# A change to a kernel

A Trainium2 kernel in raw Bass. Each change is traced through the code before it is run; then its result is given, and at the end why.

## The inputs

From the reference program:

~~~python
D_MODEL = 1024
BATCH = 1
SEQ = 256
DEPTH = 2
MLA_HEADS = 8
QK_NOPE_DIM = 64
QK_ROPE_DIM = 32
QK_HEAD_DIM = QK_NOPE_DIM + QK_ROPE_DIM
V_HEAD_DIM = 64
Q_LORA_RANK = 384
KV_LORA_RANK = 256
ROPE_THETA = 10000.0
Q_BLOCK = 128
RWKV_HEAD_DIM = 64
RWKV_HEADS = 4
RWKV_WIDTH = RWKV_HEADS * RWKV_HEAD_DIM
DECAY_LORA = 64
AAA_LORA = 64
GATE_LORA = 128
MV_LORA = 32
GN_EPS = 64e-5
CONV_WIDTH = 256
CONV_K = 3
D_FF = 4 * D_MODEL
N_BRANCH = 3
NORM_EPS = 1e-6
GATE_COLS = N_BRANCH * D_MODEL
MLA_COLS = Q_LORA_RANK + KV_LORA_RANK + QK_ROPE_DIM
RWKV_COLS = 3 * RWKV_WIDTH + DECAY_LORA + AAA_LORA + GATE_LORA
CONV_COLS = 3 * CONV_WIDTH
IN_COLS = GATE_COLS + MLA_COLS + RWKV_COLS + CONV_COLS
DEPTH_2 = 4
N_MIXERS = 4
N_CONV_LAYERS = (DEPTH_2 + 3) // 4
N_HGRN_LAYERS = (DEPTH_2 + 2) // 4
N_MLSTM_LAYERS = (DEPTH_2 + 1) // 4
N_SB_LAYERS = DEPTH_2 // 4
D_FF_2 = 2816
FFN_CONV = 3
CONV_WIDTH_2 = 31
HGRN_EXPAND = 128
HGRN_HEADS = D_MODEL // HGRN_EXPAND
def setup_inputs(seed=0):
    out = dict(first_inputs(seed))
    for name, value in second_inputs(seed + 1).items():
        if name != "x":
            out[name + "_2"] = value
    return out
def setup_inputs(seed=0):
    import zlib
    import numpy as np
    out = dict(_drawn_inputs(seed))
    spreads = {}
    factors = {'mla_q_a_norm': 8.0,
     'mla_kv_a_norm': 4.709,
     'mla_q_norm': 7.91,
     'mla_k_norm': 8.0,
     'rwkv_w2': 4.899,
     'rwkv_a0': 3.551,
     'rwkv_k_k': 3.542,
     'rwkv_k_a': 2.685,
     'rwkv_ln_w': 3.17,
     'rwkv_ln_b': 7.543,
     'rwkv_v_mu': 3.002,
     'rwkv_v0': 6.682,
     'ffn_conv_b_2': 6.168,
     'cc_b_pw1_2': 8.0,
     'cc_dw_b_2': 8.0,
     'cc_ln_g_2': 8.0,
     'cc_ln_b_2': 25.398,
     'cc_b_pw2_2': 8.0,
     'hg_lb_logits_2': 8.0,
     'hg_norm_g_2': 8.0,
     'ml_conv_b_2': 8.0,
     'ml_w_gates_2': 7.732,
     'ml_norm_g_2': 7.789,
     'ml_skip_2': 8.0}
    for name, (base, spread) in spreads.items():
        noise = np.random.default_rng([zlib.crc32(name.encode()), seed]).standard_normal(out[name].shape)
        drawn = base * np.exp(spread * noise) if base else spread * noise
        out[name] = jnp.asarray(drawn.astype(out[name].dtype))
    for name, factor in factors.items():
        out[name] = (out[name] * factor).astype(out[name].dtype)
    return out
~~~

## The kernel

This version passes the check below. Parts that the changes do not touch are left out, as marked.

~~~python
from contextlib import ExitStack, contextmanager
import numpy as np
import concourse.bass as bass
from concourse import mybir
F32 = mybir.dt.float32
I32 = mybir.dt.int32
F32R = mybir.dt.float32r
ALU = mybir.AluOpType
ACT = mybir.ActivationFunctionType
AX = mybir.AxisListType
P = 128
T = 256
NT = T // P
D = 1024
KD = D // P
L1 = 2
H_MLA, D_NOPE, D_ROPE, D_V = 8, 64, 32, 64
D_QK = D_NOPE + D_ROPE
R_Q, R_KV = 384, 256
H_RW, D_RW = 4, 64
W_RW = H_RW * D_RW
N_PAIRS = H_RW // 2
DECAY_SCALE = float(np.exp(-0.5))
R_DECAY, R_AAA, R_GATE, R_MV = 64, 64, 128, 32
# ... lines 25 to 30 left out
RMS_EPS = 1e-6
# ... lines 32 to 35 left out
KF = F2 // P
TAPS_CC, TAPS_FFN, TAPS_ML = 31, 3, 4
H_HG, C_HG = 8, 32
I_ML, H_ML, D_ML = 2 * D, 4, 512
K_ML = I_ML // P
H_SB, D_SB = 16, 64
ALPHA = (2.0 * L2) ** 0.25
UNIT = 2048
RING = 6
PIECE = 1024
CHUNK = 1024
CHUNKS = 4
TOGETHER = 4
RAW = ("w2", "a2", "v2", "g2")
ML_LAG = 5
GATE_ROWS = 32
# ... lines 52 to 57 stand in the diff
PI2_MID = float(np.float32(round((TWO_PI - PI2_HI) * 2**21) / 2**21))
PI2_LO = float(np.float32(TWO_PI - PI2_HI - PI2_MID))
PI = float(np.nextafter(np.float32(np.pi), np.float32(0)))
BIG = 3.0e38
NEG = -1.0e30
# ... lines 63 to 65 left out
class Block:
    def __init__(self, array, lead, rows, cols, diagonal=False, pad=0, k=0):
        self.pad, self.low, self.raw, self.together = pad, 0, False, 0
        self.array, self.lead, self.rows, self.cols, self.diagonal = array, lead, rows, cols, diagonal
# ... lines 70 to 73 left out
        self.side = False
# ... lines 75 to 77 left out
        lead, self.which = divmod(number, 6)
        super().__init__("ada_w_2", (lead,), (0, P), [(0, UNIT)])
        self.width, self.side, self.ends_unit, self.number, self.quarter = UNIT, True, True, number, quarter
# ... lines 81 to 85 left out
def with_sides(blocks, numbers):
    late = 3 * KD if blocks[1].k == 0 else 0
    out, window = list(blocks), (len(blocks) - late) / max(1, len(numbers))
    for n, number in reversed(list(enumerate(numbers))):
        for quarter in reversed(range(4)):
            at = late + int(window * n + max(KD * P // blocks[0].width, 0.16 * window) * quarter)
            side = SideUnit(number, quarter)
# ... lines 93 to 112 left out
def by_rounds(blocks, together=1):
# ... lines 114 to 117 left out
    first = sorted((b for b in blocks if b.tile < together), key=lambda b: (b.k, b.tile))
    first[0].starts = True
# ... lines 120 to 123 left out
def tiles(start, count, width=P):
# ... lines 125 to 213 left out
        self.index, self.order, self.unit, self.at, self.width, self.end = index, order, first.unit, first.at, 0, None
        self.first = first
# ... lines 216 to 235 left out
        self.n, self.at, self.parts = 0, {}, []
    def add(self, name, array, index, n, rows=P):
        self.at[name] = (self.n, n)
        self.parts.append((array, index, n, rows, self.n))
        self.n += n
def parameter_columns():
# ... lines 242 to 258 left out
    for i in range(L2):
        for j in range(2):
            c.add(("post_g", i, j), "post_ln_g_2", (i, j), KD)
            c.add(("post_b", i, j), "post_ln_b_2", (i, j), KD)
# ... lines 263 to 269 stand in the diff
    c.add("b_pw2", "cc_b_pw2_2", (0,), KD)
    c.add("lb", "hg_lb_logits_2", (), L2 * KD)
    c.add("hg_norm", "hg_norm_g_2", (0,), 1)
    c.add("ml_w", "ml_conv_w_2", (0,), TAPS_ML * K_ML)
# ... lines 274 to 283 left out
def shape_constants():
    i = np.arange(P)
    p, f = i[:, None], i[None, :]
    parts = {
        "ones": np.ones((P, P)),
        **{("eps", e): np.full((P, 1), e) for e in (RMS_EPS, LN_EPS, GN_EPS)},
        "freq": np.zeros((P, 1)),
# ... lines 291 to 296 stand in the diff
        "incl": np.concatenate([p <= f, np.ones((P, P)), p <= f], 1),
        "strict": p < f,
        "strict_add": np.concatenate([np.where(p < f, 0.0, NEG), np.zeros((P, P))], 1),
        "from_here": p >= f,
# ... lines 301 to 306 left out
    half = D_ROPE // 2
    for k in range(half):
        parts["freq"][[D_NOPE + k, D_NOPE + half + k, D_QK + half + k], 0] = np.float32(ROPE_THETA ** (-(k * 2.0 / D_ROPE)))
# ... lines 310 to 314 left out
    at, n = {}, 0
    for name, a in parts.items():
        at[name] = (n, a.shape[1])
        n += a.shape[1]
    return at, np.concatenate([np.asarray(a, np.float32) for a in parts.values()], 1)
class Chip:
    def __init__(self, nc, ctx, stream, out, groups, columns, constants, n_units):
        self.out = out
        self.nc, self.stream, self.groups, self.columns, self.constants = nc, stream, groups, columns, constants
        self.n_units = n_units
        def sb(name, n, dt=F32):
            return ctx.enter_context(nc.sbuf_tensor(name, [P, n], dt))
        self.rounded_tensors = {}
        def begin_at_multiple_of(edge, rest=0):
# ... lines 329 to 342 left out
        self.cols = sb("cols", columns.n)
# ... lines 344 to 352 left out
        self.psum = ctx.enter_context(nc.psum_tensor("psum", [P, 8 * BANK], F32))
        self.semaphores = Semaphores(nc, ctx)
        self.out_written = ctx.enter_context(nc.semaphore("out_written"))
        self.loaded = [ctx.enter_context(nc.semaphore(f"unit_loaded_{i}")) for i in range(RING)]
        self.weights = Weights(self, ctx)
    def col(self, name, k=0, n=1, rows=P):
        at, count = self.columns.at[name]
        assert k + n <= count
        return self.cols[0:rows, at + k:at + k + n]
    def con(self, name, rows=P, cols=None):
        at, n = self.constants[name]
        return self.const[0:rows, at:at + (cols or n)]
    def bank(self, i, n=BANK, rows=P, at=0):
        return self.psum[0:rows, i * BANK + at:i * BANK + at + n]
    def place(self, at, *dims, rows=P):
        n = int(np.prod(dims))
        assert at + n <= ARENA, (at, dims)
        ap = self.arena[0:rows, at:at + n]
        if len(dims) == 2:
            ap = ap.rearrange("p (a b) -> p a b", b=dims[1])
        elif len(dims) == 3:
            ap = ap.rearrange("p (a b c) -> p a b c", b=dims[1], c=dims[2])
        return ap
    def rounded(self, ap):
        pitch, parts = self.rounded_tensors[ap.tensor.name]
        row, col = divmod(ap.offset, pitch)
# ... lines 379 to 387 left out
    def load_unit(self, sp, u):
        slot = u % RING
        sp.dma_start(self.ring[:, slot * UNIT:(slot + 1) * UNIT], self.stream[u]).then_inc(self.loaded[slot], 16)
    def weight(self, b):
        at = (b.unit % RING) * UNIT + b.at
# ... lines 393 to 395 left out
class Weights:
    def __init__(self, chip, ctx):
        self.chip = chip
        self.chunks, self.splits = cut_chunks(chip.groups)
        signal = lambda name: ctx.enter_context(chip.nc.semaphore(name))
        self.upper_ready, self.lower_ready, self.used = signal("upper_ready"), signal("lower_ready"), signal("chunks_used")
        self.pieces_taken = signal("pieces_taken")
        self.uppers = self.lowers = 0
        self.between = lambda dve, c: None
# ... lines 405 to 413 left out
    def refill(self, sp, blocks):
        chip, per = self.chip, UNIT // PIECE
        ended = [(b.unit, self.pieces_taken, (b.number * 4 + b.quarter + 1) * per) if b.side
                 else (b.unit, self.used, b.chunk.index + 1) for b in blocks if b.ends_unit]
        for unit, signal, count in sorted(ended, key=lambda e: e[0]):
            if unit + RING < chip.n_units:
                sp.wait_ge(signal, count)
                chip.load_unit(sp, unit + RING)
    def place(self, c):
        at, to = (c.unit % RING) * UNIT + c.at, (c.order % CHUNKS) * CHUNK
        return self.chip.ring[:, at:at + c.width], self.chip.upper[:, to:to + c.width]
    def parts(self, b):
        at = (b.chunk.order % CHUNKS) * CHUNK + b.at - b.chunk.at
# ... lines 427 to 434 left out
    def act(self, act, reached, limit=None):
        while self.due(self.uppers, reached) and (limit is None or self.uppers < limit):
            c = self.splits[self.uppers]
            self.chip.wait_loaded(act, c.unit)
            if self.uppers >= CHUNKS:
                act.wait_ge(self.used, self.splits[self.uppers - CHUNKS].index + 1)
# ... lines 441 to 443 left out
    def dve(self, dve, reached, limit=None):
        while self.due(self.lowers, reached) and (limit is None or self.lowers < limit):
            c = self.splits[self.lowers]
            dve.wait_ge(self.upper_ready, c.order + 1)
# ... lines 448 to 453 left out
    def take_pieces(self, dve, order):
        chip = self.chip
        for side, j, (m, _, place) in self.pieces.get(order, ()):
            if j == 0:
                chip.wait_loaded(dve, side.unit)
# ... lines 459 to 470 left out
class Stage:
    def __init__(self, block, semaphores, busy):
        self.block, self.free, self.taken, self.busy = block, list(semaphores), [], {s.num for s in busy}
    def signals(self, *names):
        for _ in names:
            self.taken.append(self.free.pop(0))
            assert self.taken[-1].num not in self.busy
        return self.taken[len(self.taken) - len(names):]
@contextmanager
def fused(chip):
    sems = chip.semaphores
    other = sems.last
    st = Stage(None, sems.all if sems.turn == 0 else sems.all[::-1], other)
    sems.turn = 1 - sems.turn
    with chip.nc.Block(no_gpsimd_drain=True) as st.block:
# ... lines 486 to 490 left out
    sems.last = st.taken
# ... lines 492 to 498 left out
    def __call__(self, ins, done=None):
# ... lines 500 to 503 left out
def spread(ap, *dims):
    for _ in dims:
        ap = ap.unsqueeze(len(ap.shape))
    return ap.broadcast_to(list(ap.shape[:len(ap.shape) - len(dims)]) + list(dims))
def over(ap, n):
    ap = ap.unsqueeze(1)
    return ap.broadcast_to([ap.shape[0], n] + list(ap.shape[2:]))
class Steps(dict):
    def __init__(self, st, **given):
        super().__init__(**given)
        self.st = st
    def __missing__(self, name):
# ... lines 516 to 522 stand in the diff
    steps = (blocks[-1].tile + 1) // per
    most, low = {1: (4, 4), 2: (4, 0), 3: (2, 0)}[per]
    depth = depth or most
    free = free or st.signals("banks_free")[0]
    ends = [max(b.chunk.index for b in blocks if b.tile // per == i) for i in range(steps)]
    def banks(i):
        return [chip.bank(low + (i % depth) * per + j, T) for j in range(per)]
    def through(i):
# ... lines 531 to 537 stand in the diff
        w.dve(dve, ends[step] - 1)
    together = [b for b in blocks if b.tile < TOGETHER] if isinstance(x_ready, tuple) else []
    def open_step(pe, group):
        upper_ready, lower_ready = x_ready
        k = group[0].k
        pe.wait_ge(upper_ready, k + 1)
        for b in group:
            if b is b.chunk.first:
                pe.wait_ge(w.lower_ready, b.chunk.order + 1)
            if k == 0 and b.tile % per == 0 and entry:
                entry(pe, b.tile // per)
            upper, lower = w.parts(b)
            out = banks(b.tile // per)[b.tile % per][0:b.width]
# ... lines 551 to 560 left out
    def _(pe):
        for k in range(nk if together else 0):
            open_step(pe, [b for b in together if b.k == k])
        for n, b in enumerate(blocks):
            if n < len(together):
                continue
            step = b.tile // per
# ... lines 568 to 571 left out
            if n == 0 or blocks[n - 1].chunk is not b.chunk:
                if split:
                    pe.wait_ge(w.lower_ready, b.chunk.order + 1)
                if not split and (n == 0 or blocks[n - 1].unit != b.unit):
                    chip.wait_loaded(pe, b.unit)
            if b.k == 0 and b.tile % per == 0:
                if step >= depth:
                    pe.wait_ge(free, step - depth + 1)
                elif entry:
                    entry(pe, step)
            if x_ready is not None and b.tile == 0:
                pe.wait_ge(x_ready, b.k + 1)
# ... lines 584 to 626 left out
def root_of(chip, act, rstd, var, eps, root_ready):
    act.activation(rstd, var, ACT.Ln, bias=chip.con(("eps", eps))).then_inc(root_ready, 1)
    act.wait_ge(root_ready, 1)
    act.activation(rstd, rstd, ACT.Exp, scale=-0.5).then_inc(root_ready, 1)
def add_and_norm(chip, st, name, nk, x, gain, h, x_ready=None, entry=None):
# ... lines 632 to 635 left out
    squared, summed, whole_ready, upper_ready, lower_ready, var_ready, root_ready = st.signals(
        "squared", "summed", "whole_ready", "x_upper_ready", "x_lower_ready", "var_ready", "root_ready")
    upper, lower = h
    def sums(pe):
        ones = chip.con("ones")
        pe.wait_ge(summed, KD - 3)
        pe.matmul(chip.bank(2, T), ones, total, start=True, stop=False)
        for k in (KD - 2, KD - 1):
            pe.wait_ge(squared, k + 1)
            ins = pe.matmul(chip.bank(2, T), ones, squares[:, k, :], start=False, stop=(k == KD - 1))
        ins.then_inc(var_ready, 1)
# ... lines 647 to 708 left out
    project(chip, st, name, nk, epilogue, x=x, x_ready=x_ready, entry=entry, after=sums if gain else None)
# ... lines 710 to 727 left out
def first_norm(chip, st, gain, h, loaded):
# ... lines 729 to 732 left out
    squared, whole_ready, upper_ready, lower_ready, var_ready, root_ready, dve_chain, angles_ready, zeros_ready = st.signals(
# ... lines 734 to 805 left out
    shifted, exps_ready, cosines_ready, dve_chain = st.signals("shifted", "exps_ready", "cosines_ready", "bounds_chain")
# ... lines 807 to 840 left out
        project(chip, st, name, nk, store_with_act(dst), rhs=rhs)
# ... lines 842 to 850 left out
def mla_latents(chip, st, l, x_ready, opening=None):
# ... lines 852 to 893 left out
        lower_ready = st.signals("pe_squared", "table_ready", "pe_ready", "var_ready", "turned_ready", "root_ready",
                                 "whole_ready", "latent_upper_ready", "latent_lower_ready")
# ... lines 896 to 899 left out
        ones = chip.con("ones")
# ... lines 901 to 913 left out
        act.activation(rstd, chip.bank(0), ACT.Ln, bias=chip.con(("eps", RMS_EPS))).then_inc(root_ready, 1)
        act.wait_ge(root_ready, 1)
        act.activation(rstd, rstd, ACT.Exp, scale=-0.5).then_inc(root_ready, 1)
# ... lines 917 to 960 left out
    factor, top, shift, total = (chip.small[:, at:at + 16] for at in (0, 16, 32, 80))
# ... lines 962 to 1197 left out
    pair = lambda at: chip.place(WORK + at, N_PAIRS, T)
# ... lines 1199 to 1206 left out
    inv, inv_t, half, below = (square(WORK + 12544 + 1024 * n) for n in range(4))
    v_tok, b_tok, k_tok = (chip.place(WORK + at, N_PAIRS * NT, P) for at in (16640, 17152, 2048))
    work, sa = (chip.place(WORK + 11520 + 256 * n, H_RW, D_RW) for n in range(2))
    state = chip.place(WORK + 11008, N_PAIRS, D_RW)
# ... lines 1211 to 1216 left out
    col = lambda name, p: chip.col((name, l), p)
    factor, ref = chip.small[:, 32:34], chip.small[:, 40:44]
    rest, rest_v = chip.small[:, 64:72], chip.small[0:R_MV, 72:73]
# ... lines 1220 to 1239 left out
        pool.tensor_copy(inv, over(chip.con("ident"), 2 * N_PAIRS * NT)).then_inc(identity_ready, 1)
        pool.tensor_copy(inv_t, over(chip.con("ident"), 2 * N_PAIRS * NT)).then_inc(identity_ready, 1)
# ... lines 1242 to 1282 left out
    made = {name: chip.groups[name, l][-1].chunk.index + 1 for name, _, _ in loras}
# ... lines 1284 to 1289 left out
        for name, x, bank in loras:
# ... lines 1291 to 1301 left out
        for name, dst, bias, bank in [("w2", sw, "w0", 0), ("a2", a, "a0", 1)] + [("v2", share, "v0", 2)] * l:
# ... lines 1303 to 1384 left out
        pe.matmul(chip.bank(1), heads, flat(tmp), start=True, stop=True).then_inc(norms_summed, 1)
# ... lines 1386 to 1402 left out
    tap = lambda n, j: chip.col(("conv_w", l), 2 * n + j)
# ... lines 1404 to 1445 left out
        for b, part in enumerate(halves_of):
# ... lines 1447 to 1453 left out
        pe.matmul(chip.bank(7), heads, flat(tmp2), start=True, stop=True).then_inc(bonus_summed, 1)
# ... lines 1455 to 1527 left out
        for part in halves_of:
            take_below(0, part)
        dve.wait_ge(identity_ready, 2)
        for b, part in enumerate(halves_of):
# ... lines 1532 to 1536 left out
        for b, part in enumerate(halves_of):
# ... lines 1538 to 1565 left out
    y_ready, mean_ready, centred, squared, var_ready, root_ready, whole_ready, upper_ready, lower_ready = st.signals(
        "y_ready", "mean_ready", "centred", "squared", "var_ready", "root_ready", "whole_ready", "y_upper_ready",
        "y_lower_ready")
# ... lines 1569 to 1612 left out
        pe.matmul(chip.bank(1), heads, flat(y), start=True, stop=True).then_inc(mean_ready, 1)
        conv(pe, KD)
        pe.wait_ge(squared, 1)
        pe.matmul(chip.bank(2), heads, flat(y), start=True, stop=True).then_inc(var_ready, 1)
# ... lines 1617 to 1623 left out
        def taps(j):
            dve.wait_ge(pads_cleared, 1)
            dve.wait_ge(x_taken, j + 1)
            dve.tensor_scalar(z[:, j, :], u[:, j, 2:T + 2], tap(2, j), None, ALU.mult).then_inc(tapped, 1)
            for n in (1, 0):
                dve.wait_ge(tapped, 3 * j + 2 - n)
                dve.scalar_tensor_tensor(z[:, j, :], u[:, j, n:n + T], tap(n, j), z[:, j, :], ALU.mult,
                                         ALU.add).then_inc(tapped, 1)
# ... lines 1632 to 1670 left out
        act.activation(y, y_centred, ACT.Square, scale=1.0 / 8).then_inc(squared, 1)
# ... lines 1672 to 1676 left out
        act.activation(flat(rstd), chip.bank(2), ACT.Ln, bias=chip.con(("eps", GN_EPS))).then_inc(root_ready, 1)
        act.wait_ge(root_ready, 1)
        act.activation(rstd, rstd, ACT.Exp, scale=-0.5).then_inc(root_ready, 1)
# ... lines 1680 to 1727 left out
    whole_ready, upper_ready, lower_ready = st.signals("whole_ready", "merged_upper_ready", "merged_ready")
# ... lines 1729 to 1772 left out
    x_ready = add_and_norm(chip, st, ("w_out", l), KD, chip.split(merged_upper, merged),
                           lambda k: chip.col(("mlp_norm", l), k), out, x_ready=lower_ready, entry=entry)
    relu = [chip.stat[:, b * T:(b + 1) * T] for b in range(2)]
    relu_ready, whole_ready, upper_ready, inner_ready = st.signals("relu_ready", "whole_ready", "inner_upper_ready",
                                                                   "inner_ready")
# ... lines 1778 to 1811 left out
    x_ready = add_and_norm(chip, st, ("down", l), F1 // P, chip.split(inner_upper, inner), gain, out,
                           x_ready=inner_ready, entry=entry)
# ... lines 1814 to 1819 left out
        x_ready, waits = first_norm(chip, st, lambda k: chip.col(("attn_norm", 0), k), out, loaded)
# ... lines 1821 to 1833 left out
CENTRE = 3
def add_and_center(chip, st, i, j, name, nk, x, x_ready=None, entry=None, bias=None):
# ... lines 1836 to 1869 left out
    def epilogue(block, s, banks, steps):
        @block.scalar
        def _(act):
            def scale(n):
                if n >= 2:
                    act.wait_ge(free, n - 1)
                act.activation(scaled[n % 2], xs[:, n, :], ACT.Identity, scale=ALPHA if first else x_gain[:, n:n + 1],
                               bias=x_bias[:, n:n + 1]).then_inc(scaled_ready, 1)
# ... lines 1878 to 1904 left out
            for k in range(KD):
                act.wait_ge(normed, k + 1)
                if last:
                    act.activation(xs[:, k, :], xs[:, k, :], ACT.Identity, scale=gain[:, k:k + 1],
                                   bias=shift[:, k:k + 1]).then_inc(lower_ready, 1)
                    continue
                act.activation(chip.rounded(upper[:, k, :]), xs[:, k, :], ACT.Identity, scale=h_gain[:, k:k + 1],
                               bias=h_bias[:, k:k + 1]).then_inc(upper_ready, 1)
                if k:
                    act.activation(lower[:, k, :], xs[:, k, :], ACT.Identity, scale=h_gain[:, k:k + 1],
                                   bias=h_bias[:, k:k + 1]).then_inc(whole_ready, 1)
        @block.vector
        def _(dve):
# ... lines 1918 to 1922 left out
            def take(n):
                dve.wait_ge(s["ready"], s["through"](n))
                dve.wait_ge(scaled_ready, n + 1)
                dve.scalar_tensor_tensor(xs[:, n, :], banks(n)[0], gates[:, n:n + 1], scaled[n % 2],
                                         ALU.mult, ALU.add).then_inc(free, 1)
# ... lines 1928 to 2019 left out
    if last:
        @st.block.sync
        def _(sp):
            for n in range(KD // 2):
                part = slice(2 * n * T, 2 * (n + 1) * T)
                sp.wait_ge(lower_ready, 2 * (n + 1))
                sp.dma_start(chip.out[:, part], chip.x[:, part]).then_inc(chip.out_written, 16)
            sp.wait_ge(chip.out_written, 16 * (KD // 2))
    return upper_ready, lower_ready
def conv_ffn(chip, st, i, x_ready):
# ... lines 2030 to 2032 left out
    conv = [chip.place(at + b * 2 * T, 2, T) for b in range(3)]
    e = [chip.place(at + 6 * T + b * T, T) for b in range(2)]
    tap = lambda m, half, n: chip.col(("ffn_w", i), (n * 2 + half) * KF + m)
    started, gate_ready, whole_ready, upper_ready, inner_ready = st.signals(
        "conv_started", "gate_ready", "whole_ready", "inner_upper_ready", "inner_ready")
    def swiglu(block, s, banks, steps):
        @block.scalar
        def _(act):
# ... lines 2041 to 2049 left out
            def gate(m):
                act.wait_ge(s["free"], m + 1)
                act.activation(e[m % 2], conv[m % 3][:, 0, :], ACT.Silu).then_inc(gate_ready, 1)
# ... lines 2053 to 2067 left out
        def _(dve):
            chain = Chain(dve, s["dve_chain"])
            def convolve(m):
                dve.wait_ge(started, m + 1)
                for back in (1, 2):
                    for half in range(2):
                        c = conv[m % 3][:, half, :]
                        ins = dve.scalar_tensor_tensor(c[:, back:T], banks(m)[half][:, 0:T - back],
                                                       tap(m, half, 2 - back), c[:, back:T], ALU.mult, ALU.add)
                        if back == 1 and half == 1:
                            chain(ins)
                ins.then_inc(s["free"], 1)
            def multiply(m):
                dve.wait_ge(gate_ready, m + 1)
                dve.tensor_tensor(inner[:, m, :], e[m % 2], conv[m % 3][:, 1, :], ALU.mult).then_inc(whole_ready, 1)
# ... lines 2083 to 2097 left out
    went_up = project(chip, st, ("ffn_up", i), KD, swiglu, per=2, x=h, x_ready=x_ready)
    def entry(pe, step):
        pe.wait_ge(went_up["free"], (KF - 3, KF - 2, KF, KF)[step])
    return add_and_center(chip, st, i, 1, ("ffn_down", i), KF, chip.split(inner_upper, inner), x_ready=inner_ready,
                          entry=entry)
def conformer(chip, i):
# ... lines 2104 to 2130 stand in the diff
                act.wait_ge(whole_ready, k + 1)
                act.activation(chip.rounded(h_upper[:, k, :]), h_lower[:, k, :], ACT.Identity).then_inc(upper_ready, 1)
        @st.block.vector
        def _(dve):
            def lower_of(k):
# ... lines 2136 to 2141 left out
                                  ALU.mult, ALU.add).then_inc(whole_ready, 1)
                if k:
                    lower_of(k - 1)
            lower_of(KD - 1)
# ... lines 2146 to 2172 stand in the diff
                    act.wait_ge(centred, k + 1)
# ... lines 2174 to 2245 stand in the diff
        @st.block.scalar
        def _(act):
            for k in range(KD):
                act.wait_ge(scaled, k + 1)
                gain, bias = chip.col("cc_g", k), chip.col("cc_b", k)
                act.activation(chip.rounded(x_upper[:, k, :]), plain[:, k, :], ACT.Silu, scale=gain, bias=bias)
                act.activation(x[:, k, :], plain[:, k, :], ACT.Silu, scale=gain, bias=bias).then_inc(x_upper_ready, 1)
        @st.block.vector
        def _(dve):
            def lower_of(k):
                dve.wait_ge(x_upper_ready, k + 1)
                dve.tensor_tensor(chip.rounded(x[:, k, :]), x[:, k, :], chip.whole(x_upper[:, k, :]),
                                  ALU.subtract).then_inc(x_lower_ready, 1)
            for k in range(KD):
                dve.tensor_tensor(plain[:, k, :], conv[:, k, :], rstd, ALU.mult).then_inc(scaled, 1)
# ... lines 2261 to 2268 left out
def hgrn_in(chip, st, i, x_ready):
# ... lines 2270 to 2317 left out
    def _(pe):
        for at, b in enumerate(blocks):
# ... lines 2320 to 2322 left out
            if at == 0 or blocks[at - 1].chunk is not b.chunk:
                pe.wait_ge(w.lower_ready, b.chunk.order + 1)
# ... lines 2325 to 2333 left out
    def _(act):
        load_roots(act)
        for n in range(2):
# ... lines 2337 to 2340 left out
            act.activation(v[:, 0, n * BANK:(n + 1) * BANK], chip.bank(v_bank(n, 0)), ACT.Identity).then_inc(v_ready, 1)
        w.act(act, ends[1])
    @block.vector
    def _(dve):
        for n in range(2):
            w.dve(dve, ends[n] - 1)
            dve.wait_ge(w.used, ends[n] + 1)
            dve.tensor_copy(v[:, 1, n * BANK:(n + 1) * BANK], chip.bank(v_bank(n, 1))).then_inc(v_ready, 1)
# ... lines 2349 to 2383 left out
    def outputs(block, s, banks, steps):
        @block.scalar
        def _(act):
            for c in range(steps):
# ... lines 2388 to 2392 left out
                to, src, sign = ((f, b_sum, 1.0), (ke, t1, -1.0), (qe, t1, 1.0), (t2, t2, 1.0))[c % 4]
# ... lines 2394 to 2399 left out
        def _(dve):
            dve.wait_ge(qs["free"], KD)
            for c in range(steps):
# ... lines 2403 to 2405 left out
                to, other = ((f, q), (ke, k), (qe, q), (k, t2))[c % 4]
# ... lines 2407 to 2415 left out
def hgrn(chip, i):
# ... lines 2417 to 2427 left out
    k_last, state = chip.place(6 * SLOT, H_HG, P), chip.place(6 * SLOT + 1024, H_HG, P)
# ... lines 2429 to 2437 left out
    diagonal = lambda n: chip.psum[:, n * 1024:(n + 1) * 1024].rearrange("p (j t) -> p j t", t=P)
# ... lines 2439 to 2442 left out
    with fused(chip) as st:
# ... lines 2444 to 2451 left out
        def _(pe):
# ... lines 2453 to 2459 left out
            for n in range(2):
                for j in range(both[n].start, both[n].stop):
                    keys = lambda m: tiles_of(kd)[:, j, m * C_HG:(m + 1) * C_HG]
                    to = lambda m: beyond(n)[m * C_HG:(m + 1) * C_HG, j - both[n].start, (m + 1) * C_HG:P]
# ... lines 2464 to 2645 left out
    def convolve(block, s, banks, steps):
        @block.scalar
        def _(act):
            def silu(m):
                act.wait_ge(taps_done, m + 1)
                act.activation(xc[:, m, :], conv[m % 3], ACT.Silu).then_inc(xc_ready, 1)
            for m in range(steps):
                s["act_step"](act, m)
                if m >= ML_LAG:
                    take_qkv(act, m - ML_LAG)
                act.wait_ge(s["ready"], s["through"](m))
                act.activation(xm[:, m, :], banks(m)[0], ACT.Identity)
                if m >= 3:
                    act.wait_ge(xc_ready, m - 2)
                act.activation(conv[m % 3], banks(m)[0], ACT.Identity, scale=chip.col("ml_w", 3 * K_ML + m),
                               bias=chip.col("ml_b", m)).then_inc(s["free"], 1)
                if m:
                    silu(m - 1)
            silu(steps - 1)
        @block.vector
        def _(dve):
            chain = Chain(dve, s["dve_chain"])
            for m in range(steps):
                s["dve_step"](dve, m)
                dve.wait_ge(s["free"], m + 1)
                for back in (1, 2, 3):
                    tap = chip.col("ml_w", (3 - back) * K_ML + m)
                    chain(dve.scalar_tensor_tensor(conv[m % 3][:, back:T], xm[:, m, 0:T - back], tap, conv[m % 3][:, back:T],
                                                   ALU.mult, ALU.add), taps_done if back == 3 else None)
        return "act dve"
# ... lines 2676 to 2959 left out
def stick_breaking(chip, i):
# ... lines 2961 to 2967 left out
    groups = [(c0, odd) for c0 in (0, per_group) for odd in range(2)]
    buffers = [[chip.place(5 * SLOT + (3 * b + n) * (n0 + n1), n0 + n1) for n in range(3)] for b in range(2)]
    scale = float(D_SB) ** -0.5
    first = lambda ap: ap[:, 0:n0].rearrange("p (h t) -> p h t", t=T)
# ... lines 2972 to 2979 left out
    def out(st):
# ... lines 2981 to 2989 left out
        def _(pe):
            from_here, ones = chip.con("from_here"), chip.con("ones")
# ... lines 2992 to 3012 left out
            def weighted(g):
                ps, t, (c0, odd) = scores_of(g), buffers[g % 2][2], groups[g]
                pe.wait_ge(weights_ready, g + 1)
                for c in range(per_group):
                    to, hd = first(ps)[rows_of(g), c, :], 2 * (c0 + c) + odd
# ... lines 3018 to 3057 left out
        def _(act):
# ... lines 3059 to 3085 left out
            act.wait_ge(out_taken, len(groups))
# ... lines 3087 to 3089 left out
        def _(dve):
# ... lines 3091 to 3109 left out
            def take(g):
                dve.wait_ge(out_ready, g + 1)
                dve.tensor_copy(o[rows_of(g), tiles_of(g), :], first(scores_of(g))[rows_of(g)]).then_inc(out_taken, 1)
            def take_values(n):
                dve.wait_ge(w.used, last_of(n) + 1)
                dve.tensor_copy(v[:, 1, n * BANK:(n + 1) * BANK], v_bank(1)).then_inc(v_taken, 1)
# ... lines 3116 to 3144 left out
        def entry(pe, step):
            pe.wait_ge(out_taken, len(groups))
# ... lines 3147 to 3150 left out
def second_network(chip):
    for i, mixer in enumerate(MIXERS):
        out = mixer(chip, i)
        with fused(chip) as st:
            name, nk, x, x_ready, entry = out(st)
            x_ready = add_and_center(chip, st, i, 0, name, nk, x, x_ready=x_ready, entry=entry)
            x_ready = conv_ffn(chip, st, i, x_ready)
            if i + 1 < L2:
                MIXER_INPUTS[i + 1](chip, st, i + 1, x_ready)
def build(nc, x_in, cols_in, const_in, stream, positions, c_in, out, groups, columns, constants, n_units):
    with ExitStack() as ctx:
        chip = Chip(nc, ctx, stream, out, groups, columns, constants, n_units)
        first_block(chip, x_in, cols_in, const_in, positions, c_in)
        for l in range(L1):
            first_layer(chip, l)
        second_network(chip)
def features_first(a, rows=P):
    return a.reshape(-1, rows).T
def kernel(**inputs):
    import concourse.bacc as bacc
    from concourse.bass_utils import run_bass_kernel_spmd
    groups = weight_order()
    n_units = place_weights(groups)
    stream = np.zeros((n_units, P, UNIT), np.float32)
    for blocks in groups.values():
        for b in blocks:
            source = np.asarray(inputs[b.array])[b.lead]
            to = stream[b.unit, b.low:b.low + b.height, b.at:b.at + b.width]
            if b.side:
                for _, c, at in b.pieces():
                    to[:, at:at + PIECE] = source[:, c:c + P].T
            elif b.diagonal:
                for g, small in enumerate(source[b.rows[0]:b.rows[1]]):
                    to[4 * g:4 * g + 4, 4 * g:4 * g + 4] = small
            else:
                rows = source[b.rows[0]:b.rows[1]]
                at = b.pad
                for c0, c1 in b.cols:
                    to[:, at:at + c1 - c0] = rows[:, c0:c1]
                    at += c1 - c0
    columns = parameter_columns()
    cols = np.zeros((P, columns.n), np.float32)
    for array, index, n, rows, at in columns.parts:
# ... lines 3194 to 3199 stand in the diff
        else:
            cols[0:rows, at:at + n] = features_first(a, rows)
    constants, const = shape_constants()
    x = np.asarray(inputs["x"])
    x = np.ascontiguousarray(x[0].reshape(T, KD, P).transpose(2, 1, 0)).reshape(P, KD * T)
    positions = np.ascontiguousarray(inputs["positions"])
    c = np.ascontiguousarray(inputs["c_2"])
    arrays = {"stream": stream, "cols": cols, "const": const, "x": x, "positions": positions, "c": c}
# ... lines 3208 to 3216 left out
~~~

## The check

Each version is built for the chip and then run in the instruction-level simulator with its race detector on. The run must end, and the outputs must be finite and agree with the reference within bounds. A version can fail by a data race, a semaphore race, a deadlock, NaN or inf, wrong values, a read of memory that it has not written, or a refusal by the build. The simulator fills memory that was never written with NaN and refuses most reads of bytes that still belong to an earlier tile.

## Change 1, to the kernel above

~~~diff
--- before.py
+++ after.py
@@ -52,6 +52,8 @@
 ARENA = 28672
 ARENA_CUTS = (8192, 16384, 26624)
 BANK = 512
+QUAD = 32
+GROUPS_CC, ROUNDS_CC = P // QUAD, -(-TAPS_CC // (P // QUAD))
 MAGIC = 12582912.0
 TWO_PI = 2.0 * np.pi
 PI2_HI = 6.28125
@@ -263,7 +265,7 @@
         c.add(("ffn_w", i), "ffn_conv_w_2", (i,), TAPS_FFN * 2 * KF)
         c.add(("ffn_b", i), "ffn_conv_b_2", (i,), 2 * KF)
     c.add("b_pw1", "cc_b_pw1_2", (0,), 2 * KD)
-    c.add("dw_w", "cc_dw_w_2", (0,), TAPS_CC * KD)
+    c.add("dw_w", "cc_dw_w_2", (0,), KD * GROUPS_CC * ROUNDS_CC, "shifted")
     c.add("dw_b", "cc_dw_b_2", (0,), KD)
     c.add("cc_g", "cc_ln_g_2", (0,), KD)
     c.add("cc_b", "cc_ln_b_2", (0,), KD)
@@ -291,6 +293,7 @@
         "quarter": np.where((p >= D_NOPE) & (p < D_QK), 0.25, 0.0),
         "right_angle": np.where((p >= D_NOPE) & (p < D_QK), np.pi / 2, 0.0),
         "ident": p == f,
+        "quads": (p % QUAD == f)[:, 0:QUAD],
         "heads": p // D_RW == f // D_RW,
         "causal_add": np.concatenate([np.zeros((P, P)), np.where(f <= p, 0.0, NEG)], 1),
         "fold": (p % D_ROPE == f % D_ROPE) & (p >= D_NOPE),
@@ -516,7 +519,7 @@
         self[name], = self.st.signals(name)
         return self[name]
 def project(chip, st, name, nk, epilogue, x=None, rhs=None, per=1, x_ready=None, entry=None, after=None, free=None,
-            inserts=None, depth=None):
+            inserts=None, depth=None, beside=None):
     w, block = chip.weights, st.block
     blocks = [b for b in chip.groups[name] if not b.side and not b.raw]
     split = blocks[0].chunk.order is not None
@@ -531,7 +534,13 @@
         return ends[i] + 1
     @block.sync
     def _(sp):
-        w.refill(sp, chip.groups[name])
+        at = 0
+        for step in range(steps if beside else 0):
+            to = max(n for n, b in enumerate(chip.groups[name]) if not b.side and b.tile // per == step) + 1
+            w.refill(sp, chip.groups[name][at:to])
+            at = max(at, to)
+            beside(sp, step)
+        w.refill(sp, chip.groups[name][at:])
     def act_step(act, step):
         w.act(act, ends[step] - 1)
     def dve_step(dve, step):
@@ -2104,27 +2113,24 @@
     h = chip.split(*modulated(chip))
     h_upper, h_lower = modulated(chip)
     xs = chip.x[:, :].rearrange("p (c t) -> p c t", t=T)
-    pad = TAPS_CC - 1
-    u = chip.place(4 * SLOT, KD, pad + T)
+    pad, reach = TAPS_CC - 1, T + GROUPS_CC * (ROUNDS_CC - 1)
+    u = chip.place(4 * SLOT, KD, reach + GROUPS_CC)
     conv, plain = chip.place(6 * SLOT, KD, T), slot2(chip, 12)
     squares, rstd = slot2(chip, 3), chip.stat[:, 3 * T:4 * T]
     e = [chip.place(7 * SLOT + b * T, T) for b in range(2)]
-    on_pe, on_dve = (3, 5, 7), ((0, 1), (2, 4), (6,))
-    taps_of = lambda tiles: [(m, n) for m in tiles for n in range(TAPS_CC)]
-    pe_taps = taps_of(on_pe)
-    diagonals_by = (4, 8, 14, 20, 38, 56, 75, len(pe_taps))
-    n_first = 2 * SLOT // P
-    first, rest = chip.place(SLOT, n_first, P), chip.place(7 * SLOT + 2 * T, len(pe_taps) - n_first, P)
-    diagonal = lambda c: first[:, c, :] if c < n_first else rest[:, c - n_first, :]
-    tap = lambda m, n: chip.col("dw_w", n * KD + m)
-    conv_bank = lambda c: chip.bank(6 + c % 2, T)
-    half = TAPS_CC // 2
+    shifted = [chip.place(7 * SLOT + 2 * T + m * GROUPS_CC * reach, GROUPS_CC, reach) for m in range(KD)]
+    n_blocks = GROUPS_CC * ROUNDS_CC
+    ahead = 2 * SLOT // (n_blocks * QUAD)
+    diagonals = [chip.place(SLOT + m * n_blocks * QUAD, n_blocks, QUAD) for m in range(ahead)]
+    conv_bank = lambda m: 6 + m % 2
+    lag = 3
     w = chip.weights
+    n_transfers = GROUPS_CC * GROUPS_CC
     with fused(chip) as st:
-        whole_ready, upper_ready, lower_ready, glu_ready, conv_ready, conv_taken, diagonals_ready, taps_done, mean_ready, \
+        whole_ready, upper_ready, lower_ready, glu_ready, shifted_ready, conv_ready, conv_taken, diagonals_ready, mean_ready, \
             centred, squared, var_ready, root_ready = st.signals(
-                "whole_ready", "x_upper_ready", "x_lower_ready", "glu_ready", "conv_ready", "conv_taken", "diagonals_ready",
-                "taps_done", "mean_ready", "centred", "squared", "var_ready", "root_ready")
+                "whole_ready", "x_upper_ready", "x_lower_ready", "glu_ready", "shifted_ready", "conv_ready", "conv_taken",
+                "diagonals_ready", "mean_ready", "centred", "squared", "var_ready", "root_ready")
         @st.block.scalar
         def _(act):
             for k in range(KD):
@@ -2146,27 +2152,22 @@
         def glu(block, s, banks, steps):
             @block.scalar
             def _(act):
-                made = taken = 0
-                def take(c):
-                    act.wait_ge(conv_ready, c + 1)
-                    act.activation(conv[:, on_pe[c], :], conv_bank(c), ACT.Identity,
-                                   bias=chip.col("dw_b", on_pe[c])).then_inc(conv_taken, 1)
+                def take(m):
+                    act.wait_ge(conv_ready, m + 1)
+                    act.activation(conv[:, m, :], chip.bank(conv_bank(m), T), ACT.Identity,
+                                   bias=chip.col("dw_b", m)).then_inc(conv_taken, 1)
                 for m in range(KD):
                     s["act_step"](act, m)
-                    if m == 7:
-                        take(0)
+                    if m > lag:
+                        take(m - lag - 1)
                     act.wait_ge(s["ready"], s["through"](m))
                     if m >= 2:
                         act.wait_ge(glu_ready, m - 1)
                     act.activation(u[:, m, pad:pad + T], banks(m)[0], ACT.Identity, bias=chip.col("b_pw1", m))
                     act.activation(e[m % 2], banks(m)[1], ACT.Sigmoid,
                                    bias=chip.col("b_pw1", KD + m)).then_inc(s["free"], 1)
-                    for tile, n in pe_taps[made:diagonals_by[m]]:
-                        act.activation(diagonal(made), chip.con("ident"), ACT.Identity,
-                                       scale=tap(tile, n)).then_inc(diagonals_ready, 1)
-                        made += 1
-                for c in range(1, len(on_pe)):
-                    take(c)
+                for m in range(KD - lag - 1, KD):
+                    take(m)
                 w.act(act, s["last"])
                 load_roots(act)
                 for k in range(KD):
@@ -2174,72 +2175,66 @@
                     act.activation(squares[:, k, :], conv[:, k, :], ACT.Square, scale=1.0 / 32).then_inc(squared, 1)
                 act.wait_ge(var_ready, 1)
                 root_of(chip, act, rstd, chip.bank(1, T), LN_EPS, root_ready)
-            def convolve(dve, m, n):
-                if n == 0:
-                    return dve.tensor_scalar(conv[:, m, :], u[:, m, 0:T], tap(m, 0), chip.col("dw_b", m),
-                                             ALU.mult, ALU.add)
-                return dve.scalar_tensor_tensor(conv[:, m, :], u[:, m, n:n + T], tap(m, n), conv[:, m, :],
-                                                ALU.mult, ALU.add)
             @block.vector
             def _(dve):
                 chain = Chain(dve, s["dve_chain"])
-                todo = [(m, n, pair) for pair in on_dve for n in range(TAPS_CC) for m in pair]
-                state = {"taps": 0, "glus": 0}
-                def take_taps(count):
-                    for m, n, pair in todo[state["taps"]:state["taps"] + count]:
-                        if pair[-1] >= state["glus"]:
-                            return
-                        if n:
-                            dve.wait_ge(taps_done, state["taps"] - len(pair) + 1)
-                        convolve(dve, m, n).then_inc(taps_done, 1)
-                        state["taps"] += 1
-                w.between = lambda dve, c: take_taps(3 if state["glus"] < 4 else 9)
+                def build(m):
+                    if m >= ahead:
+                        dve.wait_ge(conv_ready, m - ahead + 1)
+                    dve.tensor_tensor(diagonals[m % ahead],
+                                      chip.col("dw_w", m * n_blocks, n_blocks).unsqueeze(2).broadcast_to([P, n_blocks, QUAD]),
+                                      over(chip.con("quads"), n_blocks), ALU.mult).then_inc(diagonals_ready, 1)
                 dve.memset(u[:, :, 0:pad], 0.0)
+                dve.memset(u[:, :, pad + T:], 0.0)
                 for m in range(KD):
                     s["dve_step"](dve, m)
                     dve.wait_ge(s["free"], m + 1)
                     chain(dve.tensor_tensor(u[:, m, pad:pad + T], u[:, m, pad:pad + T], e[m % 2], ALU.mult), glu_ready)
-                    state["glus"] += 1
-                w.between = lambda dve, c: None
-                take_taps(len(todo))
-                dve.wait_ge(taps_done, len(todo))
+                    build(m)
                 w.dve(dve, s["last"])
-                dve.wait_ge(conv_taken, len(on_pe))
                 dve.wait_ge(mean_ready, 1)
                 for k in range(KD):
                     dve.scalar_tensor_tensor(conv[:, k, :], chip.bank(0, T), -1.0 / D, conv[:, k, :], ALU.mult,
                                              ALU.add).then_inc(centred, 1)
             return "act dve"
-        def taps(pe, start, count):
-            for c in range(start, start + count):
-                m, n = pe_taps[c]
-                if n == 0:
-                    pe.wait_ge(glu_ready, m + 1)
-                    if c // TAPS_CC >= 2:
-                        pe.wait_ge(conv_taken, c // TAPS_CC - 1)
-                pe.wait_ge(diagonals_ready, c + 1)
-                ins = pe.matmul(conv_bank(c // TAPS_CC), diagonal(c), u[:, m, n:n + T], start=(n == 0),
-                                stop=(n == TAPS_CC - 1))
-                if n == TAPS_CC - 1:
-                    ins.then_inc(conv_ready, 1)
+        def taps(pe, m):
+            pe.wait_ge(shifted_ready, 16 * n_transfers * (m + 1))
+            pe.wait_ge(diagonals_ready, m + 1)
+            if m >= 2:
+                pe.wait_ge(conv_taken, m - 1)
+            for r in range(ROUNDS_CC):
+                for q in range(GROUPS_CC):
+                    ins = pe.matmul(chip.psum[QUAD * q:QUAD * (q + 1), conv_bank(m) * BANK:conv_bank(m) * BANK + T],
+                                    diagonals[m % ahead][:, q * ROUNDS_CC + r, :],
+                                    shifted[m][:, q, GROUPS_CC * r:GROUPS_CC * r + T],
+                                    start=(r == 0), stop=(r == ROUNDS_CC - 1))
+            ins.then_inc(conv_ready, 1)
+        def shift(sp, m):
+            sp.wait_ge(glu_ready, m + 1)
+            for n in range(GROUPS_CC):
+                for q in range(GROUPS_CC):
+                    sp.dma_start(shifted[m][QUAD * n:QUAD * (n + 1), q, :],
+                                 u[QUAD * q:QUAD * (q + 1), m, n:n + reach]).then_inc(shifted_ready, 16)
         def statistics(pe):
-            taps(pe, TAPS_CC + half, 2 * TAPS_CC - half)
             ones = chip.con("ones")
-            order = [m for pair in on_dve for m in pair] + list(on_pe)
-            for k, m in enumerate(order):
-                if m in on_pe:
-                    pe.wait_ge(conv_taken, on_pe.index(m) + 1)
-                else:
-                    pe.wait_ge(taps_done, TAPS_CC * (k // 2 * 2 + len(on_dve[k // 2])))
-                ins = pe.matmul(chip.bank(0, T), ones, conv[:, m, :], start=(k == 0), stop=(k == KD - 1))
+            def add_to_mean(k):
+                pe.wait_ge(conv_taken, k + 1)
+                return pe.matmul(chip.bank(0, T), ones, conv[:, k, :], start=(k == 0), stop=(k == KD - 1))
+            taps(pe, KD - lag)
+            for k in range(KD - lag - 1):
+                add_to_mean(k)
+            taps(pe, KD - 2)
+            add_to_mean(KD - 4)
+            taps(pe, KD - 1)
+            for k in range(KD - lag, KD):
+                ins = add_to_mean(k)
             ins.then_inc(mean_ready, 1)
             for k in range(KD):
                 pe.wait_ge(squared, k + 1)
                 ins = pe.matmul(chip.bank(1, T), ones, squares[:, k, :], start=(k == 0), stop=(k == KD - 1))
             ins.then_inc(var_ready, 1)
-        project(chip, st, ("pw1", i), KD, glu, per=2, x=h, x_ready=lower_ready, after=statistics, depth=3,
-                inserts={10: lambda pe: taps(pe, 0, half), 12: lambda pe: taps(pe, half, TAPS_CC - half),
-                         14: lambda pe: taps(pe, TAPS_CC, half)})
+        project(chip, st, ("pw1", i), KD, glu, per=2, x=h, x_ready=lower_ready, after=statistics, depth=3, beside=shift,
+                inserts={2 * (m + lag): lambda pe, m=m: taps(pe, m) for m in range(KD - lag)})
     def out(st):
         x_upper, x = slot2(chip, 5), conv
         scaled, x_upper_ready, x_lower_ready = st.signals("scaled", "x_upper_ready", "x_lower_ready")
@@ -3194,6 +3189,10 @@
         a = np.asarray(inputs[array])[index]
         if rows == "turned":
             cols[:, at] = np.concatenate([a[0:D_NOPE]] + [a[lo:hi] for lo, hi in turned(D_NOPE)])
+        elif rows == "shifted":
+            for r in range(TAPS_CC):
+                part = cols[QUAD * (r % GROUPS_CC):QUAD * (r % GROUPS_CC + 1), at + r // GROUPS_CC:at + n:ROUNDS_CC]
+                part[:] = a[r].reshape(-1, QUAD).T
         elif rows is None:
             a = a.reshape(n, P, -1).transpose(1, 0, 2).reshape(P, -1)
             cols[:, at:at + a.shape[1]] = a
~~~

### Trace

1. Hunks in order.
 - Constants: QUAD=32, GROUPS_CC=4, ROUNDS_CC=ceil(31/4)=8.
 - `dw_w` grows from 248 to 256 columns, kind "shifted". New constant `quads` [128,32].
 - `project` gains `beside`. SP refills per step, then calls `beside(sp, step)`.
 - Conformer buffers: `u` is 8×288, there are eight `shifted` tiles of 4×284, and `diagonals` has 4 slots of 32×32. Banks 6 and 7 hold the convolution. `shifted_ready` replaces `taps_done`.
 - `glu`: ACT takes all eight tiles. DVE builds the diagonals and loses its taps and its `conv_taken` wait.
 - PE `taps`, SP `shift`, `statistics` and `inserts` are rewritten.
 - Host: the "shifted" packing of `cols`.

2. Packing. Does the host layout match the device index? For tap r the host writes partitions 32·(r%4) onward, columns `at + r//4` step 8, which is 32 columns. Column j·8+r//4 holds channel group j=4m+q. The device reads `m*n_blocks` + q·8 + round, the same column. Tap 31 (partitions 96..127, round 7) stays at the zeros of `np.zeros`. Old indexing `n * KD + m` means `a` is [31, 1024], so `a[r].reshape(-1, QUAD).T` is 32×32 and fits.

3. Arithmetic. `shifted[32n+c, q, s]` = `u[32q+c, m, n+s]`. The matmul reads s=4r+t, giving u at t+4r+n, which is tap 4r+n. Before, the slice was `u[:, m, n:n+T]`. `quads` keeps only matching c. The values agree.

4. Unwritten bytes. n+reach reaches 3+284=287, so u columns 0..286 are read. `dve.memset(u[:, :, 0:pad], 0.0)` covers 0..29, ACT covers 30..285, and `dve.memset(u[:, :, pad + T:], 0.0)` covers 286..287. The last rhs slice ends at 28+256=284, inside each `shifted` row. No NaN enters.

5. Space in the arena. SLOT's line is left out; the cuts and KD·T suggest 2048. Then diagonals cover 2048..6144, u 8192..10496, conv 12288..14336, e 14336..14848, and shifted 14848+8·1136=23936. `plain` in slot 12 would begin at 24576, if slot2 counts slots. The old `rest` already reached 22656. The placement of `modulated` is left out, so only the printed overlaps are excluded. Columns and constants grow by 40 fp32, 160 bytes per partition; the total cannot be formed.

6. Operands. Is an M=32 output at partition 96 legal? The Trainium skill's TensorE page lets column tiles start at 0/32/64/96, following the output's start partition. lhsT is [128,32], rhs [128,256], output 256 fp32 within one bank. `start=(r == 0)` fires once per quadrant, and the PSUM page confines that clear to bank × quadrants written, so four open groups stay separate. The DVE build has two SBUF inputs, both starting at partition 0.

7. Slot reuse. build(4) overwrites slot 0 after `dve.wait_ge(conv_ready, m - ahead + 1)`, value 1, attached to the last matmul of taps(0). build(7) waits for 4. Bank reuse: taps(2) waits `conv_taken` 1 and taps(7) waits 6. Both are sound.

8. Bank 0. Step 6 projects into banks 0 and 1 (6%3=0), and the mean also starts in bank 0. Is step 6 read first? add_to_mean(0) alone asks only for `conv_taken` 1. But taps(5) precedes it on PE with `pe.wait_ge(conv_taken, m - 1)`, value 4. take(3) runs in ACT's iteration 7, after the reads of iteration 6 on a FIFO engine. This order holds.

9. Removed DVE wait `conv_taken`. PE waits 8 before the last mean matmul, whose `mean_ready` DVE waits on, so conv is written and read before DVE centres it.

10. Deadlock. taps(0) stands at key 6, step 3, taking keys as tiles; the insertion lines are left out. It needs shift(0), glu(0) and build(0), all dependent on step 0. A middle trip: ACT at m=5 does take(1), fed by taps(1) at step 4. Last: taps(7) needs shift(7), `conv_taken` 6 from take(5), and build(7) with `conv_ready` 4. SP's slice before shift(7) waits `used` from step 7's own matmuls, which do not depend on taps(5) onward. The orders at which side pieces are taken are left out; no cycle appears in print.

11. The DMA count. `sp.dma_start(shifted[m]...).then_inc(shifted_ready, 16)` runs 16 times per tile, 256 per tile, and PE waits `16 * n_transfers * (m + 1)`: 256, 512, ..., 2048. Are all increments up to 256 necessarily from tile 0? shift(1) is issued after `sp.wait_ge(glu_ready, m + 1)`, value 2. SP never waits for `shifted_ready`.

12. Can another wait close it? glu_ready 2 comes from DVE after `free` 2 and its own weights; build(0) and build(1) have no `conv_ready` wait. The refill slice ahead of shift(1) waits on `used` for step 0 and 1 chunks, which PE raises before taps(0) at step 3. None depends on shift(0) landing. So the sixteen transfers of tile 1, and likewise tile 2, may be in flight with tile 0's.

13. Same-queue issue does not help. The DMA page says completion is not FIFO per issuing engine, and that two DMAs in flight sharing one semaphore let a wait pass early; it asks for one semaphore per in-flight slot. Thus `shifted_ready` ≥ 256 can be met by fifteen transfers of tile 0 and one of tile 1. taps(0) could then read a piece of `shifted[0]` not landed. The ring loads use one semaphore per slot; this count has no such separation. `out_written` differs, because it waits once for its whole total.

14. Later tiles. A refill slice for step 3 may wait on step 3's `used`, which follows taps(0), so shift(3) can be held behind tile 0. Tiles 0, 1 and 2 remain unordered among themselves.

15. Weighing. Packing, arithmetic, banks and slot reuse hold in the printed lines. The fault met first is the wait at taps(0) on `shifted_ready`, which increments of different tiles can satisfy. This is a structural property of the schedule, independent of timing. The forecast is a semaphore race; the stale read behind it would be a data race. The remaining doubt is whether the detector treats one queue's transfers as ordered.

Verdict before the run: it fails with a semaphore race (chance of passing: 17 in 100).

### Result

The version failed with a semaphore race.

~~~text
SemaphoreRace: PE (I-13792) waits for semaphore $235 stage_135 >= 256, which can be met by SP (I-13482) (incremented it to 16), SP (I-13483) (incremented it to 32), SP (I-13484) (incremented it to 48), SP (I-13485) (incremented it to 64), SP (I-13486) (incremented it to 80), SP (I-13487) (incremented it to 96), SP (I-13488) (incremented it to 112), SP (I-13489) (incremented it to 128), SP (I-13490) (incremented it to 144), SP (I-13491) (incremented it to 160), SP (I-13492) (incremented it to 176), SP (I-13493) (incremented it to 192), SP (I-13494) (incremented it to 208), SP (I-13495) (incremented it to 224), SP (I-13496) (incremented it to 240), SP (I-13497) (incremented it to 256) and also by SP (I-13485) (incremented it to 64), SP (I-13486) (incremented it to 80), SP (I-13487) (incremented it to 96), SP (I-13488) (incremented it to 112), SP (I-13489) (incremented it to 128), SP (I-134
~~~

## Trying a fix

Steps 11 to 13 found it. PE (I-13792) is the wait of `taps(0)` for 256 on $235, `shifted_ready`. SP (I-13482) to (I-13497) are sixteen increments reaching 256, evidently `shift(0)`. The alternative set, cut in the message, leaves out 13482 to 13484, so later tiles' transfers must complete it.

~~~diff
--- before.py
+++ after.py
@@ -2211,4 +2211,6 @@
             ins.then_inc(conv_ready, 1)
         def shift(sp, m):
+            if m:
+                sp.wait_ge(shifted_ready, 16 * n_transfers * m)
             sp.wait_ge(glu_ready, m + 1)
             for n in range(GROUPS_CC):
~~~

SP now issues no transfer of tile m before all 256·m increments of the earlier tiles have arrived, so each PE threshold has only one possible set. The new wait depends only on transfers already issued, so it adds no cycle, and it takes no further semaphore. The risk lies in faults the first one hid: the left-out order of side pieces against the sliced refills, the arena overlaps, and the bounds on values. Chance of passing: 80 in 100.

The patched version passed the check.

The pass confirms that SP's wait at `16 * n_transfers * m` removes the race and that no deadlock or wrong value lay behind it; the patched version was not run on a chip. It cures the fault with more order than needed: transfers of different tiles no longer overlap, and refills after the wait queue behind it.

## Why change 1 failed

The deciding rule is the DMA page's: completion is not FIFO per issuing engine, and two DMAs in flight on one semaphore let a wait pass early. By that page a chip could be harmed too: PE could read a part of `shifted[0]` that has not landed (not run). The original kernel had no such transfers; its PE read `u` after `glu_ready`.

The trace in hindsight. Right outcome, right cause. Step 11 decided it by asking whose increments make up 256; steps 12 and 13 showed that tile 1's transfers need not wait for tile 0's, and both hold.

The result settles the doubt in step 15 for this wait: the detector does not treat the increments of these transfers, all issued on one queue, as ordered. The pass of the patched version, in the simulator, also bears out the packing, bank and deadlock checks of steps 2 to 10, with SP's extra wait in place. Step 5 rested on SLOT, `slot2` and `modulated`, step 10 on the insertion lines and side-piece order, and step 14 on where units end, all left out.

To carry over. When a change issues DMAs for several buffers on one counting semaphore, check whether a later buffer's transfers can be issued before the earlier wait's count has been reached; if so, a cumulative threshold does not prove that the earlier buffer has landed, even with one issuing queue.
